# A change to a kernel

A Trainium2 kernel in Tile. Each change is traced through the code before it is run; then its result is given, and at the end why.

## The inputs

From the reference program:

~~~python
D_MODEL = 1024
BATCH = 1
SEQ = 2048
DEPTH = 1
CHUNK = 64
D_MIX = D_MODEL
D_MLSTM = D_MIX // 2
D_S5 = D_MIX - D_MLSTM
MLSTM_HEADS = 4
MLSTM_HEAD_DIM = D_MLSTM // MLSTM_HEADS
CONV_WIDTH = 4
S5_GROUP = 16
S5_GROUPS = D_S5 // S5_GROUP
S5_STATE = 64
PLE_DIM = 256
N_EXPERT_GROUPS = 4
EXPERTS_PER_GROUP = 8
N_EXPERTS = N_EXPERT_GROUPS * EXPERTS_PER_GROUP
TOP_K = 2
D_EXPERT = D_MODEL // 2
MOE_BLOCK = 128
D_IN = 3 * D_MLSTM + 2 * MLSTM_HEADS + D_S5
DEEPNORM_ALPHA = (2 * DEPTH) ** 0.25
DEEPNORM_BETA = (8 * DEPTH) ** -0.25
EPS = 1e-5
kernel_name = 'hybrid_mlstm_s5_hmoe_deepnorm'
_first_inputs = setup_inputs
_narrow_inputs = setup_inputs
~~~

The reference program's inputs, by name, type and shape:

~~~text
x: float32 [1, 2048, 1024]
p: float32 [1, 1, 2048, 256]
w_in: float32 [1, 1024, 2056]
conv_w: float32 [1, 4, 512]
conv_b: float32 [1, 512]
w_q: float32 [1, 4, 128, 128]
w_k: float32 [1, 4, 128, 128]
b_i: float32 [1, 4]
b_f: float32 [1, 4]
mh_g: float32 [1, 512]
lam_re: float32 [1, 32, 64]
lam_im: float32 [1, 32, 64]
log_dt: float32 [1, 32]
b_re: float32 [1, 32, 64, 16]
b_im: float32 [1, 32, 64, 16]
c_re: float32 [1, 32, 16, 64]
c_im: float32 [1, 32, 16, 64]
d_skip: float32 [1, 32, 16]
w_glu: float32 [1, 512, 512]
b_glu: float32 [1, 512]
s5_g: float32 [1, 512]
w_out: float32 [1, 1024, 1024]
ln1_g: float32 [1, 1024]
ln1_b: float32 [1, 1024]
w_grp: float32 [1, 1024, 4]
b_grp: float32 [1, 4]
w_rt: float32 [1, 1024, 32]
b_rt: float32 [1, 32]
w_eg: float32 [1, 32, 1024, 512]
w_eu: float32 [1, 32, 1024, 512]
w_ed: float32 [1, 32, 512, 1024]
ln2_g: float32 [1, 1024]
ln2_b: float32 [1, 1024]
w_pg: float32 [1, 1024, 1024]
b_pg: float32 [1, 1024]
w_pp: float32 [1, 256, 1024]
ple_g: float32 [1, 1024]
~~~

## The kernel

This version passes the check below. Parts that the changes do not touch are left out, as marked.

~~~python
from contextlib import ExitStack
import concourse.bass as bass
import concourse.tile as tile
from concourse import mybir
from concourse._compat import with_exitstack
F32 = mybir.dt.float32
F32R = mybir.dt.float32r
BF16 = mybir.dt.bfloat16
FP16 = mybir.dt.float16
I32 = mybir.dt.int32
AF = mybir.ActivationFunctionType
OP = mybir.AluOpType
AX = mybir.AxisListType
PSUM = bass.MemoryType.PSUM
DRAM = bass.MemoryType.DRAM
S = 2048
D = 1024
DM = 512
H = 4
DH = 128
NT = 16
E = 32
ALPHA = 2.0 ** 0.25
EPS = 1e-5
PI = 3.141592653589793
class K:
    pass
def psum(k, ctx, **bufs):
    k.pb = bufs
    k.psp = ctx.enter_context(k.tc.tile_pool(name="ps", bufs=1, reuse_waits="tile", space=PSUM))
def ptile(k, tag, shape):
    return k.psp.tile(shape, F32, name=tag, tag=tag, bufs=k.pb[tag])
def split(nc, k, hi, lo, src):
    nc.scalar.activation(hi, src, AF.Copy)
    nc.vector.tensor_tensor(lo, src, hi.bitcast(F32), OP.subtract)
def mm3(nc, ps, l, r, start, stop):
    nc.tensor.matmul(ps, lhsT=l[0], rhs=r[0], start=start, stop=False)
    nc.tensor.matmul(ps, lhsT=l[0], rhs=r[1], start=False, stop=False)
    nc.tensor.matmul(ps, lhsT=l[1], rhs=r[0], start=False, stop=stop)
def bcast_row(ap, n, parts=128):
    return bass.AP(tensor=ap.tensor, offset=ap.offset, ap=[[0, parts], [1, n]])
def weight_units(k, src, kcs, n, per, gain=None):
    nc = k.nc
    units = []
    for u in range(0, kcs, per):
        raw = k.sb.tile([128, per, n], F32, name="wraw", tag="R", bufs=2)
        w = k.sb.tile([128, 2, per, n], F32R, name="wsp", tag="H", bufs=4)
        units.append((raw, w, u))
    def emit():
        for raw, w, u in units:
            nc.sync.dma_start(raw, src[:, u:u + per, :])
            for j in range(per):
                if gain is None:
                    split(nc, k, w[:, 0, j], w[:, 1, j], raw[:, j])
                else:
                    gc = gain[:, u + j:u + j + 1]
                    nc.scalar.activation(w[:, 0, j], raw[:, j], AF.Copy, scale=gc)
                    nc.vector.scalar_tensor_tensor(w[:, 1, j], raw[:, j], gc, w[:, 0, j].bitcast(F32),
                                                   OP.mult, OP.subtract)
                yield
    def get(kc, a=0, b=n):
        w = units[kc // per][1]
        return w[:, 0, kc % per, a:b], w[:, 1, kc % per, a:b]
    return get, emit()
def drain(g):
    for _ in g:
        pass
def step(g, n=1):
    for _ in range(n):
        if next(g, StopIteration) is StopIteration:
            return False
    return True
def load_x(k, src, t):
    nc = k.nc
    raw = k.s5.tile([128, 8, 128], F32, name="xraw", tag="xrw", bufs=2)
    nc.sync.dma_start(raw, src[t])
    xs = k.s5.tile([128, 2, 8, 128], F32R, name="xsp", tag="xs", bufs=2)
    split(nc, k, xs[:, 0], xs[:, 1], raw)
    return xs
def proj_tile(k, xs, getw, pieces):
    nc = k.nc
    out = []
    for a, b in pieces:
        ps = ptile(k, "mm", [128, 512])
        for kc in range(8):
            mm3(nc, ps[:, 0:b - a], (xs[:, 0, kc], xs[:, 1, kc]), getw(kc, a, b), kc == 0, kc == 7)
        out.append(ps[:, 0:b - a])
    return out
def cmul(nc, eng, o_r, o_i, a_r, a_i, b_r, b_i, t):
    eng.tensor_tensor(t[0], a_r, b_r, OP.mult)
    eng.tensor_tensor(t[1], a_i, b_i, OP.mult)
    eng.tensor_tensor(t[2], a_r, b_i, OP.mult)
    eng.tensor_tensor(t[3], a_i, b_r, OP.mult)
    eng.tensor_tensor(o_r, t[0], t[1], OP.subtract)
    eng.tensor_tensor(o_i, t[2], t[3], OP.add)
def s5_prepare(k, ins):
    nc, sb = k.nc, k.s5
    v = nc.vector
    def small(name, n=16):
        return sb.tile([128, n], F32, name=name, bufs=1)
    prm = sb.tile([128, 3, 16], F32, name="s5prm", bufs=1)
    nc.scalar.dma_start(prm, ins["s5prm"])
    bre = sb.tile([128, 2, 16, 16], F32, name="s5b", bufs=1)
    nc.scalar.dma_start(bre, ins["s5b"])
    cre = k.s5c = sb.tile([128, 2, 16, 16], F32, name="s5c", bufs=1)
    nc.scalar.dma_start(cre, ins["s5c"])
    dcol = k.s5d = sb.tile([32, 16], F32, name="s5d", bufs=1)
    nc.scalar.dma_start(dcol, ins["s5d"])
    eye = k.s5eye = sb.tile([32, 16], F32, name="s5eye", bufs=1)
# ... lines 110 to 129 left out
    cs = sb.tile([128, 2, 16], F32, name="cs", bufs=1)
# ... lines 131 to 136 left out
    P = k.s5P = sb.tile([128, 2, 16, 17], F32, name="s5P", bufs=1)
    tmp = [sb.tile([128, 16, 8], F32, name=f"ptmp{i}", bufs=1) for i in range(4)]
# ... lines 139 to 149 left out
    for j in range(4):
        n = sb.tile([128, 2, 16], F32, name=f"cs{j}", bufs=1)
# ... lines 152 to 178 left out
    bb = k.s5bb = sb.tile([128, 2, 16, 16], F32, name="s5bb", bufs=1)
    t4 = [sb.tile([128, 16, 16], F32, name=f"btmp{i}", bufs=1) for i in range(4)]
    crb, cib = (a.unsqueeze(2).to_broadcast([128, 16, 16]) for a in (cr, ci))
    cmul(nc, v, bb[:, 0], bb[:, 1], crb, cib, bre[:, 0], bre[:, 1], t4)
    blk = k.s5blk = sb.tile([128, 2, 16, 32], F32, name="s5blk", bufs=1)
    v.memset(blk, 0.0)
    for g in range(2):
        pp = slice(64 * g, 64 * g + 64)
        v.tensor_copy(blk[pp, 0, :, 16 * g:16 * g + 16], bb[pp, 0])
        v.tensor_scalar(blk[pp, 1, :, 16 * g:16 * g + 16], bb[pp, 1], -1.0, None, OP.mult)
    yield
    ph = k.s5ph = sb.tile([128, 2, 16, 128], F32, name="s5ph", bufs=1)
# ... lines 191 to 195 left out
    while n < 127:
        m = min(n, 127 - n)
        if n == 1:
            t = [sb.tile([128, 16, 64], F32, name=f"pht{i}", tag="T4", bufs=8) for i in range(4)]
# ... lines 200 to 205 left out
def s5_tables(k, q, T):
    nc, sb = k.nc, k.s5
    pr = slice(2 * q, 2 * q + 2)
    P, bb, cc = k.s5P, k.s5bb, k.s5c
    shp = [128, 2, 16, 16]
    wt = sb.tile([128, 2, 2, 256], F32, name="wt", tag="T4", bufs=8)
    tmp = [sb.tile([128, 2, 17, 16], F32, name=f"tmp{i}", tag=f"s5tmp{i}", bufs=1) for i in range(4)]
    def pw(c, a, b):
        return P[:, c, pr, a:b].unsqueeze(3).to_broadcast([128, 2, b - a, 16])
    def ch(m, c, n):
        return m[:, c, pr, :].unsqueeze(2).to_broadcast([128, 2, n, 16])
# ... lines 217 to 220 left out
    T.w = sb.tile([128, 2, 2, 2, 128], F32, name="w", tag="T4", bufs=8)
    for a in range(2):
        ps = ptile(k, "tr", [128, 2, 2, 128])
        for kt in range(2):
            for c in range(2):
                nc.tensor.transpose(ps[:, kt, c], wt[:, c, a, 128 * kt:128 * kt + 128], k.ident)
        nc.scalar.activation(T.w[:, a], ps, AF.Copy)
        yield
    T.ca = sb.tile([128, 2, 2, 272], F32, name="ca", tag="T4", bufs=8)
# ... lines 230 to 232 left out
    gs = sb.tile([32, 2, 368], F32, name="gs", bufs=1)
    nc.vector.memset(gs[:, :, 0:112], 0.0)
    ps = ptile(k, "st", [128, 2, 256])
    for a in range(2):
        for c in range(2):
            nc.tensor.matmul(ps[0:32, a], lhsT=k.s5blk[:, c, 2 * q + a], rhs=T.ca[:, c, a, 0:256],
                             start=c == 0, stop=c == 1)
    nc.scalar.activation(gs[:, :, 112:368], ps[0:32], AF.Copy)
    yield
    for a in range(2):
# ... lines 243 to 246 left out
    T.tp = sb.tile([128, 2, 2, 256], F32, name="tp", tag="T4", bufs=8)
# ... lines 248 to 253 left out
def s5_main(k, q, T):
    nc, sb = k.nc, k.s5
    v = nc.vector
    z = sb.tile([128, 16, 64], F32, name="z", tag="T4", bufs=8)
    nc.sync.dma_start(z, k.zd[:, :, 64 * q:64 * q + 64])
    yield
    zg = sb.tile([128, 4, 256], F32, name="zg", tag="T4", bufs=8)
    nc.scalar.activation(zg.rearrange("p g (t c) -> p g t c", c=16),
                         z.rearrange("p t (g c) -> p g t c", c=16), AF.Copy)
    yield
    u = sb.tile([128, 4, 2, 128], F32, name="u", tag="T4", bufs=8)
    for a in range(2):
        ps = ptile(k, "tr", [128, 2, 2, 128])
        for g in range(2):
            for kt in range(2):
                gg = 2 * a + g
                nc.tensor.transpose(ps[:, g, kt], zg[:, gg, 128 * kt:128 * kt + 128], k.ident)
        nc.scalar.activation(u[:, 2 * a:2 * a + 2], ps, AF.Copy)
        yield
    L = sb.tile([128, 2, 2, 128], F32, name="L", bufs=1)
    for a in range(2):
        ps = ptile(k, "st", [128, 2, 128])
        for c in range(2):
            for g in range(2):
# ... lines 278 to 283 left out
    t = [sb.tile([128, 2, 128], F32, name=f"t{i}", bufs=1) for i in range(4)]
    X = sb.tile([128, 2, 2, 128], F32, name="X", bufs=1)
# ... lines 286 to 292 left out
    Y = sb.tile([128, 2, 2, 128], F32, name="Y", bufs=1)
# ... lines 294 to 298 left out
    S_ = sb.tile([128, 2, 2, 128], F32, name="S", bufs=1)
# ... lines 300 to 308 left out
    gy = sb.tile([128, 16, 64], F32, name="gy", tag="T4", bufs=8)
    ps = ptile(k, "yb", [128, 2, 2, 256])
    for a in range(2):
# ... lines 312 to 316 left out
        for c in range(2):
            for g in range(2):
                pp = slice(64 * g, 64 * g + 64)
                nc.tensor.matmul(ps[:, g, a], lhsT=S_[pp, c, a], rhs=T.ca[pp, c, a, 16:272],
                                 start=False, stop=c == 1)
# ... lines 322 to 328 left out
def s5_stream(k, ins):
    for _ in s5_prepare(k, ins):
        yield
    T = [K() for _ in range(8)]
# ... lines 333 to 346 left out
def phase1(k, ins):
    nc = k.nc
    with ExitStack() as ctx:
        psum(k, ctx, mm=2, tr=2, st=2, yb=1)
        k.s5 = ctx.enter_context(k.tc.tile_pool(name="s5", bufs=1, reuse_waits="tile"))
        get_us, ld = weight_units(k, ins["w_us"], 8, 512, 4)
# ... lines 353 to 357 left out
        for t in range(NT):
# ... lines 359 to 364 left out
            zt = k.s5.tile([128, 520], F32, name="ev", tag="ev", bufs=2)
            nc.scalar.activation(zt[:, 0:512], ps, AF.Copy)
            nc.sync.dma_start(k.zd[:, 15 - t, :], zt[:, 0:512])
            for _ in range(2):
                if not k.s5_ready:
                    step(s5)
            if t >= 8:
                step(ld_v)
        while not k.s5_ready:
            step(s5)
        drain(ld_v)
        get_o, ld_o = weight_units(k, ins["w_oif"], 8, 520, 4)
        for t in range(NT):
# ... lines 378 to 380 left out
            vt = k.s5.tile([128, 520], F32, name="ev", tag="ev", bufs=2)
            nc.scalar.activation(vt[:, 0:512], ps, AF.Copy)
            nc.sync.dma_start(k.vod[128 * t:128 * t + 128, 0:512], vt[:, 0:512])
            step(s5, 4)
            step(k.fill)
            if t >= 8:
                step(ld_o)
        drain(ld_o)
        for t in range(NT):
# ... lines 390 to 393 left out
            ot = k.s5.tile([128, 520], F32, name="ev", tag="ev", bufs=2)
            nc.scalar.activation(ot[:, 0:260], p0, AF.Tanh, scale=0.5)
            nc.scalar.activation(ot[:, 260:512], p1[:, 0:252], AF.Tanh, scale=0.5)
            nc.scalar.activation(ot[:, 512:520], p1[:, 252:260], AF.Copy)
            nc.sync.dma_start(k.vod[128 * t:128 * t + 128, 512:1024], ot[:, 0:512])
            nc.vector.tensor_copy(k.gates[:, :, t], ot[:, 512:520].rearrange("p (a h) -> p a h", a=2))
            step(s5, 4)
            step(k.fill)
        drain(s5)
        drain(k.fill)
def glu_pass(k, ins):
    nc, v = k.nc, k.nc.vector
    with ExitStack() as ctx:
        psum(k, ctx, mm=3, tr=3, st=2)
        p = ctx.enter_context(k.tc.tile_pool(name="glu", bufs=1, reuse_waits="tile"))
        get_w, ld = weight_units(k, ins["w_glu"], 4, 512, 4)
        bg = p.tile([128, 512], F32, name="bglu")
        nc.scalar.dma_start(bg, bcast_row(ins["b_glu"], 512))
        drain(ld)
        G, GT = {}, {}
        def load(t):
            G[t] = p.tile([128, 512], F32, name="g", bufs=4)
            nc.sync.dma_start(G[t], k.gyd[128 * t:128 * t + 128])
        def tr(t):
            ps = ptile(k, "tr", [128, 4, 128])
            for c in range(4):
                nc.tensor.transpose(ps[:, c], G[t][:, 128 * c:128 * c + 128], k.ident)
            GT[t] = p.tile([128, 2, 4, 128], F32R, name="gt", bufs=2)
            split(nc, k, GT[t][:, 0], GT[t][:, 1], ps)
        for t in range(3):
            load(t)
        tr(0)
        for t in range(NT):
            if t == 2:
# ... lines 428 to 430 left out
            if t + 1 < NT:
                tr(t + 1)
            ps = ptile(k, "mm", [128, 512])
            for c in range(4):
                mm3(nc, ps, (GT[t][:, 0, c], GT[t][:, 1, c]), get_w(c), c == 0, c == 3)
            zb = p.tile([128, 512], F32, name="zb", bufs=2)
            v.tensor_tensor(zb, ps, bg, OP.add)
            nc.scalar.activation(zb, zb, AF.Tanh, scale=0.5)
            s2 = p.tile([128, 512], F32, name="s2", bufs=2)
            v.scalar_tensor_tensor(s2, zb, 1.0, G[t], OP.add, OP.mult)
            sq = p.tile([128, 2], F32, name="sq", bufs=2)
            nc.scalar.activation(zb, s2, AF.Square, accum_out=sq[:, 0:1])
            v.tensor_scalar(sq[:, 0:1], sq[:, 0:1], 1.0 / 512, 4 * EPS, OP.mult, OP.add)
            nc.gpsimd.tensor_tensor(sq[:, 1:2], sq[:, 0:1], k.mhalf[:, 0:1], OP.pow)
            nc.scalar.activation(s2, s2, AF.Copy, scale=sq[:, 1:2])
            nc.sync.dma_start(k.ysd[128 * t:128 * t + 128], s2)
def gate_prep(k, ins, p):
    nc, v = k.nc, k.nc.vector
    def t(name, shape=(64, 128)):
        return p.tile(list(shape), F32, name=name)
    ps = ptile(k, "tr", [128, 2, 128])
    for c in range(2):
        nc.tensor.transpose(ps[0:64, c], k.gates[:, c].rearrange("p t h -> p (t h)"), k.ident)
    ig, fg, ea, u, l = t("ig"), t("fg"), t("ea"), t("u"), t("l")
    v.tensor_scalar(ig, ps[0:64, 0], k.bif[:, 0:1], None, OP.add)
# ... lines 456 to 476 left out
    v.tensor_tensor_scan(cm, zero, g, -3.0e38, OP.add, OP.max)
    pr = ptile(k, "st", [128, 2, 128])
    nc.tensor.transpose(pr[0:1, 0, 0:64], bc[:, 127:128], k.ident[0:64, 0:64])
    nc.tensor.transpose(pr[0:1, 1, 0:64], cm[:, 127:128], k.ident[0:64, 0:64])
    row = t("row", (1, 3, 17, 4))
    v.memset(row[:, 2, 0], 0.0)
# ... lines 483 to 487 left out
    mrow = row[:, 2, 0:16].rearrange("p a b -> p (a b)")
    pm = ptile(k, "st", [128, 2, 128])
    nc.tensor.matmul(pm[:, 0, 0:64], lhsT=one[0:1, :], rhs=mrow, start=True, stop=True)
    k.mprev = k.const.tile([128, 64], F32, name="mprev")
    v.tensor_copy(k.mprev, pm[:, 0, 0:64])
    pm2 = ptile(k, "st", [128, 2, 128])
    nc.tensor.matmul(pm2[0:64, 0, 0:1], lhsT=mrow, rhs=one[0:1, 0:1], start=True, stop=True)
    mc = t("mc", (64, 1))
# ... lines 496 to 499 left out
    nc.scalar.activation(bc, bc, AF.Exp, scale=-1.0)
    pt = ptile(k, "tr", [128, 2, 128])
    nc.tensor.transpose(pt[:, 0, 0:64], g, k.ident[0:64, 0:64])
    nc.tensor.transpose(pt[:, 1, 0:64], bc, k.ident[0:64, 0:64])
    k.gcol, k.encol = k.const.tile([128, 64], F32, name="gcol"), k.const.tile([128, 64], F32, name="encol")
    v.tensor_copy(k.gcol, pt[:, 0, 0:64])
    v.tensor_copy(k.encol, pt[:, 1, 0:64])
def mlstm_pass(k, ins):
    nc, v = k.nc, k.nc.vector
    with ExitStack() as ctx:
        psum(k, ctx, mm=4, tr=2, yb=1)
        p = ctx.enter_context(k.tc.tile_pool(name="ml", bufs=1, reuse_waits="tile"))
        get_um, ld = weight_units(k, ins["w_um"], 8, 512, 4)
        cw = p.tile([128, 5, 4], F32, name="cw")
        nc.scalar.dma_start(cw, ins["convp"])
        mask = p.tile([128, 128], F32, name="mask")
        nc.scalar.dma_start(mask, ins["c_mask"])
        wqr = p.tile([128, 8, 128], F32, name="wqr", tag="x3r", bufs=2)
        nc.scalar.dma_start(wqr, ins["w_qk"])
        wq = p.tile([128, 2, 8, 128], F32R, name="wq")
        split(nc, k, wq[:, 0], wq[:, 1], wqr)
        X, UM, Q, KT = {}, {}, {}, {}
        def load(g):
            X[g] = p.tile([128, 2, 8, 256], F32R, name="x3", bufs=2)
            for a in range(2):
                raw = p.tile([128, 8, 128], F32, name="x3r", tag="x3r", bufs=2)
                nc.sync.dma_start(raw, ins["xt"][2 * g + a])
                split(nc, k, X[g][:, 0, :, 128 * a:128 * a + 128], X[g][:, 1, :, 128 * a:128 * a + 128], raw)
        load(0)
        drain(ld)
        C = p.tile([128, H, 129], F32, name="C", bufs=2)
        v.memset(C, 0.0)
        VT = [p.tile([128, H, 129], F32, name=f"vt{i}") for i in range(2)]
        for i in range(2):
            v.memset(VT[i][:, :, 128:129], 1.0)
        def proj(g):
            UM[g] = p.tile([128, H, 259], F32, name="um", bufs=2)
            if g == 0:
                v.memset(UM[g][:, :, 0:3], 0.0)
            else:
                v.tensor_copy(UM[g][:, :, 0:3], UM[g - 1][:, :, 256:259])
            acc = p.tile([128, H, 256], F32, name="acc", bufs=1)
            for h in range(H):
                ps = ptile(k, "mm", [128, 512])
                for kc in range(8):
                    wh, wl = get_um(kc, 128 * h, 128 * h + 128)
                    mm3(nc, ps[:, 0:256], (wh, wl), (X[g][:, 0, kc], X[g][:, 1, kc]), kc == 0, kc == 7)
                nc.scalar.activation(UM[g][:, h, 3:259], ps[:, 0:256], AF.Copy)
                v.tensor_scalar(acc[:, h], UM[g][:, h, 3:259], cw[:, 3, h:h + 1], cw[:, 4, h:h + 1], OP.mult, OP.add)
                for j in range(3):
                    v.scalar_tensor_tensor(acc[:, h], UM[g][:, h, j:j + 256], cw[:, j, h:h + 1], acc[:, h],
                                           OP.mult, OP.add)
                yield
            c2 = p.tile([128, H, 256], F32, name="c2", bufs=1)
            nc.scalar.activation(c2, acc, AF.Tanh, scale=0.5)
            v.scalar_tensor_tensor(c2, c2, 1.0, acc, OP.add, OP.mult)
            cs = p.tile([128, 2, H, 256], F32R, name="cs3", bufs=1)
            split(nc, k, cs[:, 0], cs[:, 1], c2)
            yield
            Q[g] = p.tile([128, H, 256], F32, name="qT", bufs=2)
            KT[g] = p.tile([128, H, 256], F32, name="kT", bufs=2)
            for h in range(H):
                for a, dst, sc in ((0, Q[g], 0.5), (1, KT[g], 0.5 * DH ** -0.5)):
                    ps = ptile(k, "mm", [128, 512])
                    mm3(nc, ps[:, 0:256], (wq[:, 0, 4 * a + h], wq[:, 1, 4 * a + h]),
                        (cs[:, 0, h], cs[:, 1, h]), True, True)
                    nc.scalar.activation(dst[:, h], ps[:, 0:256], AF.Copy, scale=sc)
                yield
        def chunk(j):
# ... lines 569 to 574 left out
            th = p.tile([128, 512], F32, name="tho", bufs=2)
            nc.sync.dma_start(th, k.vod[t0:t0 + 128, 512:1024])
            MB = p.tile([128, H, 128], F32, name="MB", bufs=2)
# ... lines 578 to 580 left out
            IB = MB
            Dm = p.tile([128, H, 128], F32, name="Dm", bufs=2)
            nc.gpsimd.tensor_tensor(Dm, MB, mask.unsqueeze(1).to_broadcast([128, H, 128]), OP.add)
            for h in range(H):
                nc.scalar.activation(IB[:, h], MB[:, h], AF.Exp, scale=-1.0, bias=k.mprev[:, 4 * j + h:4 * j + h + 1])
            for h in range(H):
                nc.scalar.activation(Dm[:, h], Dm[:, h], AF.Exp, scale=-1.0, bias=k.gcol[:, 4 * j + h:4 * j + h + 1])
            psS = ptile(k, "tr", [128, H, 128])
            for h in range(H):
                nc.tensor.matmul(psS[:, h], lhsT=kT[:, h], rhs=qT[:, h], start=True, stop=True)
            psK = ptile(k, "tr", [128, H, 128])
            for h in range(H):
                nc.tensor.transpose(psK[:, h], kT[:, h], k.ident)
            yield
            qi = p.tile([128, H, 128], F32, name="qi", bufs=1)
            nc.gpsimd.tensor_tensor(qi, qT, IB, OP.mult)
            P = p.tile([128, H, 128], F32, name="P", bufs=1)
            v.tensor_tensor(P, psS, Dm, OP.mult)
            kn = p.tile([128, H, 128], F32, name="kn", bufs=1)
            for h in range(H):
                nc.scalar.activation(kn[:, h], psK[:, h], AF.Copy, scale=Dm[:, h, 127:128])
            Cs = p.tile([128, H, 129], F32, name="Cs", bufs=1)
            for h in range(H):
                nc.scalar.activation(Cs[:, h], C[:, h], AF.Copy, scale=IB[:, h, 127:128])
            yield
            psA = ptile(k, "yb", [128, H, 256])
# ... lines 607 to 610 left out
            d4 = p.tile([128, 8, H], F32, name="d4", bufs=2)
# ... lines 612 to 615 left out
            t1 = p.tile([128, H, 128], F32, name="t1", bufs=2)
# ... lines 617 to 621 left out
            C = p.tile([128, H, 129], F32, name="C", bufs=2)
            v.tensor_tensor(C, psC[:, :, 0:129], Cs, OP.add)
            yield
            st = p.tile([128, H, 6], F32, name="st6", bufs=2)
            mv = p.tile([128, H, 2], F32, name="mv", bufs=2)
            for h in range(H):
                v.bn_stats(st[:, h], t1[:, h])
            for h in range(H):
                v.bn_aggr(mv[:, h], st[:, h])
            v.tensor_tensor(d4[:, 2], mv[:, :, 1], d4[:, 1], OP.mult)
            v.tensor_tensor(d4[:, 2], d4[:, 2], d4[:, 1], OP.mult)
# ... lines 633 to 637 left out
            y = p.tile([128, H, 128], F32, name="y3", bufs=1)
            for h in range(H):
                nc.scalar.activation(y[:, h], t1[:, h], AF.Identity, scale=d4[:, 4, h:h + 1], bias=d4[:, 5, h:h + 1])
            nc.sync.dma_start(k.ymd[t0:t0 + 128], y.rearrange("p h d -> p (h d)"))
            yield
        def chunks(g):
            a, b = chunk(2 * g), chunk(2 * g + 1)
            step(a, 4)
            yield
            for x in (a, b):
                for _ in x:
                    yield
        drain(proj(0))
        for g in range(8):
            if g + 1 < 8:
                load(g + 1)
            gens = [chunks(g)]
            if g + 1 < 8:
                gens.append(proj(g + 1))
            while gens:
                for x in list(gens):
                    if not step(x):
                        gens.remove(x)
def bcast_tile(k, p, src, n, name):
    t = p.tile([128, n], F32, name=name)
    k.nc.scalar.dma_start(t, bcast_row(src, n))
    return t
def layer_norm(k, p, r, g, b, out):
    nc, v = k.nc, k.nc.vector
    st = p.tile([128, 2, 6], F32, name="lnst", bufs=2)
    for i in range(2):
        v.bn_stats(st[:, i], r[:, 512 * i:512 * i + 512])
    m = p.tile([128, 5], F32, name="lnm", bufs=2)
    v.bn_aggr(m[:, 0:2], st)
    v.tensor_scalar(m[:, 2:3], m[:, 1:2], EPS, None, OP.add)
    nc.gpsimd.tensor_tensor(m[:, 3:4], m[:, 2:3], k.mhalf[:, 0:1], OP.pow)
    v.scalar_tensor_tensor(m[:, 4:5], m[:, 0:1], -1.0, m[:, 3:4], OP.mult, OP.mult)
    nc.scalar.activation(r, r, AF.Identity, scale=m[:, 3:4], bias=m[:, 4:5])
    nc.gpsimd.tensor_tensor(r, r, g, OP.mult)
    v.tensor_tensor(out, r, b, OP.add)
def route_consts(k, ins, p):
    nc = k.nc
    k.lg = p.tile([128, NT, 36], F32, name="lg")
    k.oh = p.tile([128, 2, NT, E], BF16, name="oh")
    for n, w in (("rc", 76), ("tokid", NT), ("b128", 16), ("keep", 512), ("iota", 128), ("tri", 128)):
        t = p.tile([128, w], F32, name=n)
        nc.scalar.dma_start(t, ins["c_" + n])
        setattr(k, n, t)
    k.trib = p.tile([128, 128], BF16, name="trib")
    nc.vector.tensor_copy(k.trib, k.tri)
    k.onesb = p.tile([128, 128], BF16, name="onesb")
    nc.vector.memset(k.onesb, 1.0)
    k.ecol = p.tile([E, 1], BF16, name="ecol")
    nc.vector.tensor_copy(k.ecol, k.tokid[0:E, 0:1])
def out_pass(k, ins):
    nc, v = k.nc, k.nc.vector
    with ExitStack() as ctx:
        psum(k, ctx, mm=4, tr=3, st=1)
        p = ctx.enter_context(k.tc.tile_pool(name="op", bufs=1, reuse_waits="tile"))
        route_consts(k, ins, p)
        gain = p.tile([128, 8], F32, name="gain")
        nc.scalar.dma_start(gain, ins["gain"])
        get_w, ld = weight_units(k, ins["w_out"], 8, 1024, 2, gain)
        g1 = bcast_tile(k, p, ins["ln1_g"], 1024, "g1")
        b1 = bcast_tile(k, p, ins["ln1_b"], 1024, "b1")
        br = p.tile([36, 1], F32, name="br")
        nc.scalar.dma_start(br, ins["b_r"])
        wr = p.tile([128, 8, 36], F32, name="wr")
        nc.scalar.dma_start(wr, ins["w_r"])
        M, MT, XN, X1 = {}, {}, {}, {}
        def load(t):
            M[t] = p.tile([128, 1024], F32, name="mix", tag="mix", bufs=2)
            nc.sync.dma_start(M[t][:, 0:512], k.ymd[128 * t:128 * t + 128])
            nc.sync.dma_start(M[t][:, 512:1024], k.ysd[128 * t:128 * t + 128])
            XN[t] = p.tile([128, 1024], F32, name="xn", bufs=2)
            nc.sync.dma_start(XN[t], ins["x"][128 * t:128 * t + 128])
        def mixt(t):
            MT[t] = p.tile([128, 2, 8, 128], F32R, name="mt", tag="mt", bufs=2)
            for a in range(2):
                ps = ptile(k, "tr", [128, 4, 128])
                for c in range(4):
                    nc.tensor.transpose(ps[:, c], M[t][:, 512 * a + 128 * c:512 * a + 128 * c + 128], k.ident)
                split(nc, k, MT[t][:, 0, 4 * a:4 * a + 4], MT[t][:, 1, 4 * a:4 * a + 4], ps)
        def proj(t):
            r = p.tile([128, 1024], F32, name="r", tag="r", bufs=2)
            for a in range(2):
                ps = ptile(k, "mm", [128, 512])
                for kc in range(8):
                    mm3(nc, ps, (MT[t][:, 0, kc], MT[t][:, 1, kc]), get_w(kc, 512 * a, 512 * a + 512),
                        kc == 0, kc == 7)
                v.scalar_tensor_tensor(r[:, 512 * a:512 * a + 512], XN[t][:, 512 * a:512 * a + 512], ALPHA, ps,
                                       OP.mult, OP.add)
            X1[t] = p.tile([128, 1024], F32, name="x1", bufs=2)
            layer_norm(k, p, r, g1, b1, X1[t])
            nc.sync.dma_start(k.x1d[128 * t:128 * t + 128], X1[t])
        def logits(t):
            xT = p.tile([128, 8, 128], F32, name="x1T", bufs=2)
            for a in range(2):
                ps = ptile(k, "tr", [128, 4, 128])
                for c in range(4):
                    nc.tensor.transpose(ps[:, c], X1[t][:, 512 * a + 128 * c:512 * a + 128 * c + 128], k.ident)
                nc.scalar.activation(xT[:, 4 * a:4 * a + 4], ps, AF.Copy)
            ps = ptile(k, "st", [128, 512])
            for kc in range(8):
                nc.tensor.matmul(ps[0:36, 0:128], lhsT=wr[:, kc], rhs=xT[:, kc], start=kc == 0, stop=kc == 7)
            lt = p.tile([36, 128], F32, name="lgT", bufs=2)
            nc.scalar.activation(lt, ps[0:36, 0:128], AF.Identity, bias=br)
            ps = ptile(k, "tr", [128, 512])
            nc.tensor.transpose(ps[:, 0:36], lt, k.ident[0:36, 0:36])
            v.tensor_copy(k.lg[:, t], ps[:, 0:36])
        load(0)
        load(1)
        drain(ld)
        mixt(0)
        for t in range(NT):
            if t + 2 < NT:
                load(t + 2)
            if t + 1 < NT:
                mixt(t + 1)
            proj(t)
            if t:
                logits(t - 1)
            if t % 4 == 0 and t:
                route(k, p, t - 4, t)
        ple = ple_pass(k, ins, p)
        next(ple)
        logits(NT - 1)
        route(k, p, NT - 4, NT)
        dispatch(k, ins)
        drain(ple)
def route(k, p, a, b):
    nc, v = k.nc, k.nc.vector
    n = b - a
    def t(name, *s):
        return p.tile([128, n, *s], F32, name="rt_" + name, bufs=2)
    def bc(x, m):
        return x.unsqueeze(2).to_broadcast([128, n, m])
    def red(o, i, op):
        v.tensor_reduce(o, i, AX.X, op)
    def first(vals, top, w, m, name):
        s = t(name + "s", m)
        v.tensor_tensor(s, vals, bc(top, m), OP.is_equal)
        v.tensor_tensor(s, s, w.unsqueeze(1).to_broadcast([128, n, m]), OP.mult)
        r = t(name + "r")
        red(r, s, OP.max)
        o = t(name + "o", m)
        v.tensor_tensor(o, s, bc(r, m), OP.is_equal)
        return o
    w4, w8 = k.rc[:, 0:4], k.rc[:, 4:12]
    gl = k.lg[:, a:b, 0:4]
    mx, e = t("mx"), t("e", 4)
    red(mx, gl, OP.max)
    v.tensor_tensor(e, gl, bc(mx, 4), OP.subtract)
    nc.scalar.activation(e, e, AF.Exp)
    se, me = t("se"), t("me")
    red(se, e, OP.add)
    red(me, e, OP.max)
    og = first(e, me, w4, 4, "g")
    v.reciprocal(se, se)
    v.tensor_tensor(me, me, se, OP.mult)
    pr = t("pr", 4, 8)
    v.tensor_tensor(pr, k.lg[:, a:b, 4:36].rearrange("p n (g j) -> p n g j", g=4),
                    og.unsqueeze(3).to_broadcast([128, n, 4, 8]), OP.mult)
    ei = t("ei", 8)
    red(ei, pr.rearrange("p n g j -> p n j g"), OP.add)
    m1, m2 = t("m1"), t("m2")
    red(m1, ei, OP.max)
    o1 = first(ei, m1, w8, 8, "a")
    v.scalar_tensor_tensor(ei, o1, -3.0e38, ei, OP.mult, OP.add)
    red(m2, ei, OP.max)
    o2 = first(ei, m2, w8, 8, "b")
    v.tensor_tensor(m2, m2, m1, OP.subtract)
    nc.scalar.activation(m2, m2, AF.Exp)
    v.tensor_scalar(m1, m2, 1.0, None, OP.add)
    v.reciprocal(m1, m1)
    v.tensor_tensor(k.ew[:, 0, a:b], me, m1, OP.mult)
    v.tensor_tensor(k.ew[:, 1, a:b], k.ew[:, 0, a:b], m2, OP.mult)
    for i, o in enumerate((o1, o2)):
        v.tensor_tensor(k.oh[:, i, a:b].rearrange("p n (g j) -> p n g j", g=4),
                        og.unsqueeze(3).to_broadcast([128, n, 4, 8]),
                        o.unsqueeze(2).to_broadcast([128, n, 4, 8]), OP.mult)
CAP3, CAP2 = 4, 14
NSTAT = E + CAP2 + CAP3
NOVF = 26
NB = NSTAT + NOVF
def dispatch(k, ins):
    nc, v = k.nc, k.nc.vector
    with ExitStack() as ctx:
        p = ctx.enter_context(k.tc.tile_pool(name="dp", bufs=1, reuse_waits="tile"))
        def t(name, *s, dt=F32):
            return p.tile(list(s), dt, name="dp_" + name)
        ohs = t("ohs", 128, NT, E, dt=BF16)
        v.tensor_tensor(ohs, k.oh[:, 0], k.oh[:, 1], OP.add)
        flat = ohs.rearrange("p t e -> p (t e)")
        psT = ptile(k, "mm", [128, 512])
        nc.tensor.matmul(psT, lhsT=k.onesb, rhs=flat, start=True, stop=True)
        psL = ptile(k, "mm", [128, 512])
        nc.tensor.matmul(psL, lhsT=k.trib, rhs=flat, start=True, stop=True)
        tot = t("tot", 128, E, NT)
# ... lines 837 to 842 left out
        v.scalar_tensor_tensor(key, cnt, float(E), k.rc[:, 12:44], OP.mult, OP.add)
        pst = ptile(k, "st", [128, 512])
        nc.tensor.transpose(pst[0:E, 0:128], key, k.ident)
        kc = t("kc", E, 1)
        v.tensor_copy(kc, pst[0:E, 0:1])
        lt = t("lt", E, E, dt=BF16)
        v.tensor_scalar(lt, key[0:E], kc, None, OP.is_lt)
        gt = t("gt", E, E)
        v.tensor_scalar(gt, key[0:E], kc, None, OP.is_gt)
        pc = t("pc", E, 1)
        v.tensor_reduce(pc, gt, AX.X, OP.add)
        psp = ptile(k, "st", [128, 512])
        nc.tensor.matmul(psp[:, 0:E], lhsT=k.onesb[0:E], rhs=lt, start=True, stop=True)
        ohp = t("ohp", E, E, dt=BF16)
        v.tensor_scalar(ohp, k.iota[0:E, 0:E], pc, None, OP.is_equal)
        pse = ptile(k, "tr", [128, 512])
        nc.tensor.matmul(pse[0:1, 0:E], lhsT=k.ecol, rhs=ohp, start=True, stop=True)
        v.tensor_copy(k.eid[:, 0:E], pse[0:1, 0:E])
# ... lines 861 to 879 left out
        v.tensor_copy(ob[:, 1], oi)
        pso = ptile(k, "st", [128, 512])
        for i in range(2):
            nc.tensor.transpose(pso[0:E, 128 * i:128 * i + 128], ob[:, i], k.ident)
        oc = t("oc", E, 2)
        v.tensor_copy(oc, pso[0:E, 0:256:128])
        m0, m1 = t("m0", E, E), t("m1", E, E, dt=BF16)
        v.tensor_scalar(m0, k.iota[0:E, 0:E], oc[:, 0:1], None, OP.is_ge)
        v.scalar_tensor_tensor(m1, k.iota[0:E, 0:E], oc[:, 1:2], m0, OP.is_lt, OP.mult)
        psv = ptile(k, "tr", [128, 512])
        nc.tensor.matmul(psv[0:1, 0:E], lhsT=k.ecol, rhs=m1, start=True, stop=True)
        v.tensor_copy(k.eid[:, E:2 * E], psv[0:1, 0:E])
# ... lines 892 to 899 left out
        def bt(x):
            return x.unsqueeze(1).to_broadcast([128, NT, E])
        V = t("V", 128, NT, E)
# ... lines 903 to 915 left out
        v.scalar_tensor_tensor(rf, gf, -128.0, de, OP.mult, OP.add)
        psi = ptile(k, "mm", [128, 512])
        for i in range(2):
            for tt in range(NT):
                o1 = p.tile([128, 128], FP16, name="o1", bufs=3)
                v.tensor_scalar(o1, k.iota, rf[:, i, tt:tt + 1], None, OP.is_equal)
                o2 = p.tile([128, NB], FP16, name="o2", bufs=3)
# ... lines 923 to 925 left out
EUNITS = [("g", 0), ("g", 1), ("u", 0), ("u", 1), ("d", 0), ("d", 1)]
RING = 8
def expert_src(k, ins, reg, name, half):
    if name == "d":
        w = ins["w_ed"][bass.ds(reg, 1), 256 * half:256 * half + 256]
    else:
        w = ins["w_eg" if name == "g" else "w_eu"][bass.ds(reg, 1), 512 * half:512 * half + 512]
    return w.rearrange("o (k p) n -> p (o k) n", p=128)
def unit_tiles(k, name):
    shape = [2, 1024] if name == "d" else [4, 512]
    raw = k.hp.tile([128] + shape, F32, name="eraw", tag="R", bufs=3)
    w = k.hp.tile([128, 2] + shape, F32R, name="ew", tag="H", bufs=RING)
    return raw, w
def unit_get(units, name, kc, a, b):
    per = 2 if name == "d" else 4
    w = units[name, kc // per]
    return w[:, 0, kc % per, a:b], w[:, 1, kc % per, a:b]
def split_unit(k, w, raw, pool=False):
    nc = k.nc
    nc.scalar.activation(w[:, 0], raw, AF.Copy)
    eng = nc.gpsimd if pool else nc.vector
    eng.tensor_tensor(w[:, 1], raw, w[:, 0].bitcast(F32), OP.subtract)
class Block:
    def __init__(self, k, idx, units, dst):
        self.k, self.idx, self.units, self.dst = k, idx, units, dst
    def gather(self):
        k = self.k
        self.x = k.mp.tile([128, 1024], F32, name="xg", bufs=2)
        k.nc.gpsimd.indirect_dma_start(out=self.x, out_offset=None, in_=k.x1d,
                                       in_offset=bass.IndirectOffsetOnAxis(ap=self.idx, axis=0))
    def tr(self):
        k = self.k
        self.xt = k.mp.tile([128, 2, 8, 128], F32R, name="xt", bufs=2)
        transpose8(k, self.x, self.xt)
    def up(self, name):
        k = self.k
        ps = ptile(k, "mm", [128, 512])
        for kc in range(8):
            mm3(k.nc, ps, (self.xt[:, 0, kc], self.xt[:, 1, kc]), unit_get(self.units, name, kc, 0, 512),
                kc == 0, kc == 7)
        if name == "g":
            self.h = k.mp.tile([128, 512], F32, name="h", bufs=2)
            k.nc.scalar.activation(self.h, ps, AF.Silu)
        else:
            k.nc.vector.tensor_tensor(self.h, self.h, ps, OP.mult)
    def ht(self):
        k = self.k
        self.hT = k.mp.tile([128, 2, 4, 128], F32R, name="hT", bufs=2)
        ps = ptile(k, "tr", [128, 4, 128])
        for c in range(4):
            k.nc.tensor.transpose(ps[:, c], self.h[:, 128 * c:128 * c + 128], k.ident)
        split(k.nc, k, self.hT[:, 0], self.hT[:, 1], ps)
    def down(self):
        k = self.k
        y = k.mp.tile([128, 1024], F32, name="y", bufs=2)
        for a in range(2):
            ps = ptile(k, "yo", [128, 512])
            for kc in range(4):
                mm3(k.nc, ps, (self.hT[:, 0, kc], self.hT[:, 1, kc]),
                    unit_get(self.units, "d", kc, 512 * a, 512 * a + 512), kc == 0, kc == 3)
            k.nc.scalar.activation(y[:, 512 * a:512 * a + 512], ps, AF.Copy)
        k.nc.scalar.dma_start(self.dst, y)
def transpose8(k, x, xt):
    for a in range(2):
        ps = ptile(k, "tr", [128, 4, 128])
        for c in range(4):
            k.nc.tensor.transpose(ps[:, c], x[:, 512 * a + 128 * c:512 * a + 128 * c + 128], k.ident)
        split(k.nc, k, xt[:, 0, 4 * a:4 * a + 4], xt[:, 1, 4 * a:4 * a + 4], ps)
def overflow(k, ins):
# ... lines 995 to 997 left out
    with k.tc.For_i(0, n, 1) as i:
# ... lines 999 to 1005 left out
        ic = k.mp.tile([128, 1], I32, name="ic")
        nc.vector.tensor_copy(ic, k.idx[:, bass.ds(i + NSTAT, 1)])
        b = Block(k, ic, units, rows[bass.ds(i + NSTAT, 1)].rearrange("o p n -> p (o n)"))
        b.gather()
        b.tr()
        b.up("g")
        b.up("u")
        b.ht()
        b.down()
def ple_pass(k, ins, p):
    nc = k.nc
    raw = k.sb.tile([128, 2, 1024], F32, name="wraw", tag="R", bufs=2)
    nc.sync.dma_start(raw, ins["w_pp"])
    w = p.tile([128, 2, 2, 1024], F32R, name="wpp")
    split(nc, k, w[:, 0], w[:, 1], raw)
    P = []
    def load(g):
        r = p.tile([128, 4, 2, 128], F32, name="pr", tag="mix", bufs=2)
        nc.sync.dma_start(r, ins["pt"][4 * g:4 * g + 4].rearrange("t p k n -> p t k n"))
        P.append(p.tile([128, 2, 4, 2, 128], F32R, name="pt", tag="mt", bufs=2))
        split(nc, k, P[g][:, 0], P[g][:, 1], r)
    load(0)
    load(1)
    yield
    for t in range(NT):
        o = p.tile([128, 1024], F32, name="po", tag="r", bufs=2)
        g, j = t // 4, t % 4
        for a in range(2):
            ps = ptile(k, "mm", [128, 512])
            sl = slice(512 * a, 512 * a + 512)
            for kc in range(2):
                mm3(nc, ps, (P[g][:, 0, j, kc], P[g][:, 1, j, kc]), (w[:, 0, kc, sl], w[:, 1, kc, sl]),
                    kc == 0, kc == 1)
            nc.scalar.activation(o[:, sl], ps, AF.Copy)
        nc.scalar.dma_start(k.pled[128 * t:128 * t + 128], o)
        if j == 3 and g + 2 < 4:
            load(g + 2)
def experts(k, ins):
    nc = k.nc
    caps = [3] * CAP3 + [2] * (CAP2 - CAP3) + [1] * (E - CAP2)
    base = [sum(caps[:i]) for i in range(E)]
    order = []
    for i in range(CAP2):
        order += [i, CAP2 + i]
    order += list(range(2 * CAP2, E))
    overflow(k, ins)
    seq = []
    for p in order:
        u = {}
        for name, half in EUNITS:
            seq.append((p, name, half, u))
    units = {p: seq[6 * i][3] for i, p in enumerate(order)}
    raws, done = {}, 0
    regs = {}
    def issue(i):
        if i >= len(seq) or i in raws:
            return
        p, name, half, u = seq[i]
        if p not in regs:
            regs[p] = nc.sync.value_load(k.eid[0:1, p:p + 1], min_val=0, max_val=E - 1)
        raw = k.hp.tile([128, 2, 1024] if name == "d" else [128, 4, 512], F32, name="eraw", tag="R", bufs=3)
        nc.sync.dma_start(raw, expert_src(k, ins, regs[p], name, half))
        raws[i] = raw
    alive = [0]
    def wstep(n=1):
        nonlocal done
        for _ in range(n):
# ... lines 1073 to 1077 left out
            w = k.hp.tile([128, 2, 2, 1024] if name == "d" else [128, 2, 4, 512], F32R, name="ew", tag="H",
# ... lines 1079 to 1093 left out
    wstep(6)
    blocks[0].tr()
    wstep(2)
    for b in range(n + 1):
# ... lines 1098 to 1104 left out
        if b + 1 < n:
            blocks[b + 1].tr()
        if b < n:
            blocks[b].up("u")
# ... lines 1109 to 1118 left out
def final(k, ins, out):
    nc, v = k.nc, k.nc.vector
    with ExitStack() as ctx:
        psum(k, ctx, mm=4, tr=4)
        p = ctx.enter_context(k.tc.tile_pool(name="fin", bufs=1, reuse_waits="tile"))
        W = []
# ... lines 1125 to 1132 left out
        gp = bcast_tile(k, p, ins["ple_g"], 1024, "gp")
        Y, XN, PL, X2, XT = {}, {}, {}, {}, {}
        def load(t):
            yy = k.hp.tile([128, 2, 1024], F32, name="yy", tag="R", bufs=3)
            Y[t] = [yy[:, 0], yy[:, 1]]
            for i in range(2):
                y = Y[t][i]
                nc.gpsimd.indirect_dma_start(out=y, out_offset=None, in_=k.yb,
                                             in_offset=bass.IndirectOffsetOnAxis(ap=k.dest[:, i, t:t + 1], axis=0))
            XN[t] = p.tile([128, 1024], F32, name="xn", bufs=2)
            nc.sync.dma_start(XN[t], k.x1d[128 * t:128 * t + 128])
        def ln(t):
            y0, y1 = Y[t]
            nc.scalar.activation(y0, y0, AF.Copy, scale=k.ew[:, 0, t:t + 1])
            v.scalar_tensor_tensor(y0, y1, k.ew[:, 1, t:t + 1], y0, OP.mult, OP.add)
            v.scalar_tensor_tensor(y0, XN[t], ALPHA, y0, OP.mult, OP.add)
            X2[t] = p.tile([128, 1024], F32, name="x2", bufs=3)
            layer_norm(k, p, y0, g2, b2, X2[t])
        def tr(t):
            XT[t] = k.hp.tile([128, 2, 8, 128], F32R, name="xt2", tag="H", bufs=RING)
            transpose8(k, X2[t], XT[t])
        def gate(t):
            pl = p.tile([128, 1024], F32, name="pl", bufs=2)
            nc.sync.dma_start(pl, k.pled[128 * t:128 * t + 128])
            gt = p.tile([128, 1024], F32, name="gt", bufs=2)
            sq = p.tile([128, 2], F32, name="sq", bufs=2)
# ... lines 1159 to 1162 left out
            for a in range(2):
                ps = ptile(k, "mm", [128, 512])
                for kc in range(8):
                    w = W[kc // 2]
                    sl = slice(512 * a, 512 * a + 512)
                    mm3(nc, ps, (XT[t][:, 0, kc], XT[t][:, 1, kc]), (w[:, 0, kc % 2, sl], w[:, 1, kc % 2, sl]),
                        kc == 0, kc == 7)
                v.tensor_tensor(gt[:, sl], ps, bp[:, sl], OP.add)
            nc.scalar.activation(gt, gt, AF.Sigmoid)
            v.scalar_tensor_tensor(gt, pl, sq[:, 1:2], gt, OP.mult, OP.mult)
# ... lines 1173 to 1178 left out
        ln(1)
        tr(0)
        for t in range(NT):
            if t + 3 < NT:
                load(t + 3)
            if t + 1 < NT:
                tr(t + 1)
            if t + 2 < NT:
                ln(t + 2)
            gate(t)
def build(tc, ins, outs, dbg=()):
# ... lines 1190 to 1192 left out
    with ExitStack() as ctx:
        k.const = ctx.enter_context(tc.tile_pool(name="const", bufs=1, reuse_waits="tile"))
        k.dr = ctx.enter_context(tc.tile_pool(name="dr", bufs=1, reuse_waits="tile", space=DRAM))
        k.ident = k.const.tile([128, 128], F32, name="ident")
        nc.scalar.dma_start(k.ident, ins["c_ident"])
        k.bif = k.const.tile([64, 2], F32, name="bif")
        nc.scalar.dma_start(k.bif, ins["bif"])
        k.zd = k.dr.tile([128, 16, 512], F32, name="zd")
        k.gd = k.dr.tile([8, 2, 2, 16, 368], F32, name="gd")
        k.gyd = k.dr.tile([S, 512], F32, name="gyd")
        k.vod = k.dr.tile([S, 1024], F32, name="vod")
        with ExitStack() as c1:
            k.sb = c1.enter_context(tc.tile_pool(name="sb", bufs=1, reuse_waits="tile"))
            k.gates = k.const.tile([128, 2, NT, 4], F32, name="gates")
            k.ysd = k.dr.tile([S, 512], F32, name="ysd")
            k.ymd = k.dr.tile([S, 512], F32, name="ymd")
            k.md = k.dr.tile([64, 128], F32, name="md")
            k.mhalf = k.const.tile([128, 16], F32, name="mhalf")
            nc.vector.memset(k.mhalf, -0.5)
            k.yb = k.dr.tile([NB * 128, D], F32, name="yb")
            zero = k.const.tile([128, 1, 128], F32, name="zero")
            nc.vector.memset(zero, 0.0)
            def fill():
                for g in range(NOVF):
                    r = k.yb[128 * (NSTAT + g):128 * (NSTAT + g) + 128]
                    nc.sync.dma_start(r.rearrange("p (a n) -> p a n", a=8), zero.to_broadcast([128, 8, 128]))
                    yield
# ... lines 1220 to 1223 left out
            k.pled = k.dr.tile([S, D], F32, name="pled")
            k.x1d = k.dr.tile([S, D], F32, name="x1d")
            cst = k.const
            k.ew = cst.tile([128, 2, NT], F32, name="ew")
            k.dest = cst.tile([128, 2, NT], I32, name="dest")
            k.idx = cst.tile([128, NB], I32, name="idx")
            k.eid = cst.tile([1, 2 * E], I32, name="eid")
            k.nov = cst.tile([1, 1], I32, name="nov")
            out_pass(k, ins)
        with ExitStack() as c2:
            k.hp = c2.enter_context(tc.tile_pool(name="hp", bufs=1, reuse_waits="tile"))
            with ExitStack() as c3:
                k.mp = c3.enter_context(tc.tile_pool(name="mp", bufs=1, reuse_waits="tile"))
                psum(k, c3, mm=3, tr=3, yo=2)
                experts(k, ins)
            final(k, ins, outs["out"])
        for name in dbg:
            nc.sync.dma_start(outs["d_" + name], getattr(k, name))
def layout(d):
# ... lines 1243 to 1246 left out
    def kp(w):
        return c(w.reshape(-1, 128, w.shape[-1]).transpose(1, 0, 2))
# ... lines 1249 to 1256 left out
    def pl(m):
        return m.reshape(16, 128, *m.shape[2:]).swapaxes(0, 1)
# ... lines 1259 to 1263 left out
    a["bif"] = c(np.tile(np.stack([d["b_i"][0], d["b_f"][0]], 1), (16, 1)))
# ... lines 1265 to 1276 left out
    a["c_rc"] = c(np.tile(rc, (128, 1)))
    a["c_tokid"] = (np.arange(NT)[None, :] * 128 + np.arange(128)[:, None]).astype(f)
    a["c_b128"] = c(np.tile(np.arange(16) * 128, (128, 1)).astype(f))
    a["c_keep"] = c(np.tile((np.arange(512) % NT != 0), (128, 1)).astype(f))
    a["c_iota"] = c(np.tile(np.arange(128), (128, 1)).astype(f))
# ... lines 1282 to 1289 left out
    a["c_eye32"] = c(np.tile(np.eye(16, dtype=np.float32), (2, 1)))
    return a
_INS = ["x", "p", "w_in", "conv_w", "conv_b", "w_q", "w_k", "b_i", "b_f", "mh_g", "lam_re", "lam_im", "log_dt",
        "b_re", "b_im", "c_re", "c_im", "d_skip", "w_glu", "b_glu", "s5_g", "w_out", "ln1_g", "ln1_b",
        "w_grp", "b_grp", "w_rt", "b_rt", "w_eg", "w_eu", "w_ed", "ln2_g", "ln2_b", "w_pg", "b_pg", "w_pp", "ple_g"]
def kernel(**inputs):
# ... lines 1296 to 1300 left out
    ins = {n[3:]: nc.dram_tensor(n, a.shape, mybir.dt.from_np(a.dtype), kind="ExternalInput").ap()
           for n, a in arrays.items()}
    out = nc.dram_tensor("out_0", (S, D), F32, kind="ExternalOutput").ap()
# ... lines 1304 to 1308 left out
~~~

## The check

Each version is built for the chip and then run in the instruction-level simulator with its race detector on. The run must end, and the outputs must be finite and agree with the reference within bounds. A version can fail by a data race, a semaphore race, a deadlock, NaN or inf, wrong values, a read of memory that it has not written, or a refusal by the build. The simulator fills memory that was never written with NaN and refuses most reads of bytes that still belong to an earlier tile. Tile gives a tile its slot at its first write; tiles of one tag take their slots in the order in which the code first writes them, while other ready work may be reordered; a deadlock over slots is found when the kernel is built.

## Change 1, to the kernel above

~~~diff
--- before.py
+++ after.py
@@ -718,33 +718,38 @@
                 for c in range(4):
                     nc.tensor.transpose(ps[:, c], M[t][:, 512 * a + 128 * c:512 * a + 128 * c + 128], k.ident)
                 split(nc, k, MT[t][:, 0, 4 * a:4 * a + 4], MT[t][:, 1, 4 * a:4 * a + 4], ps)
-        def proj(t):
-            r = p.tile([128, 1024], F32, name="r", tag="r", bufs=2)
-            for a in range(2):
-                ps = ptile(k, "mm", [128, 512])
-                for kc in range(8):
-                    mm3(nc, ps, (MT[t][:, 0, kc], MT[t][:, 1, kc]), get_w(kc, 512 * a, 512 * a + 512),
-                        kc == 0, kc == 7)
-                v.scalar_tensor_tensor(r[:, 512 * a:512 * a + 512], XN[t][:, 512 * a:512 * a + 512], ALPHA, ps,
-                                       OP.mult, OP.add)
-            X1[t] = p.tile([128, 1024], F32, name="x1", bufs=2)
-            layer_norm(k, p, r, g1, b1, X1[t])
-            nc.sync.dma_start(k.x1d[128 * t:128 * t + 128], X1[t])
-        def logits(t):
-            xT = p.tile([128, 8, 128], F32, name="x1T", bufs=2)
+        R, XT, LT = {}, {}, {}
+        def proj(t, a):
+            if a == 0:
+                R[t] = p.tile([128, 1024], F32, name="r", tag="r", bufs=2)
+            sl = slice(512 * a, 512 * a + 512)
+            ps = ptile(k, "mm", [128, 512])
+            for kc in range(8):
+                mm3(nc, ps, (MT[t][:, 0, kc], MT[t][:, 1, kc]), get_w(kc, 512 * a, 512 * a + 512), kc == 0, kc == 7)
+            v.scalar_tensor_tensor(R[t][:, sl], XN[t][:, sl], ALPHA, ps, OP.mult, OP.add)
+            if a == 1:
+                X1[t] = p.tile([128, 1024], F32, name="x1", bufs=2)
+                layer_norm(k, p, R[t], g1, b1, X1[t])
+                nc.sync.dma_start(k.x1d[128 * t:128 * t + 128], X1[t])
+        def xtr(t):
+            XT[t] = p.tile([128, 8, 128], F32, name="x1T", bufs=2)
             for a in range(2):
                 ps = ptile(k, "tr", [128, 4, 128])
                 for c in range(4):
                     nc.tensor.transpose(ps[:, c], X1[t][:, 512 * a + 128 * c:512 * a + 128 * c + 128], k.ident)
-                nc.scalar.activation(xT[:, 4 * a:4 * a + 4], ps, AF.Copy)
+                nc.scalar.activation(XT[t][:, 4 * a:4 * a + 4], ps, AF.Copy)
+        def logits(t):
             ps = ptile(k, "st", [128, 512])
             for kc in range(8):
-                nc.tensor.matmul(ps[0:36, 0:128], lhsT=wr[:, kc], rhs=xT[:, kc], start=kc == 0, stop=kc == 7)
-            lt = p.tile([36, 128], F32, name="lgT", bufs=2)
-            nc.scalar.activation(lt, ps[0:36, 0:128], AF.Identity, bias=br)
-            ps = ptile(k, "tr", [128, 512])
-            nc.tensor.transpose(ps[:, 0:36], lt, k.ident[0:36, 0:36])
-            v.tensor_copy(k.lg[:, t], ps[:, 0:36])
+                nc.tensor.matmul(ps[0:36, 0:128], lhsT=wr[:, kc], rhs=XT[t][:, kc], start=kc == 0, stop=kc == 7)
+            LT[t] = p.tile([36, 128], F32, name="lgT", bufs=6)
+            nc.scalar.activation(LT[t], ps[0:36, 0:128], AF.Identity, bias=br)
+        def router(a):
+            ps = ptile(k, "st", [128, 4, 128])
+            for j in range(4):
+                nc.tensor.transpose(ps[:, j, 0:36], LT[a + j], k.ident[0:36, 0:36])
+            v.tensor_copy(k.lg[:, a:a + 4], ps[:, :, 0:36])
+            route(k, p, a, a + 4)
         load(0)
         load(1)
         drain(ld)
@@ -754,15 +759,20 @@
                 load(t + 2)
             if t + 1 < NT:
                 mixt(t + 1)
-            proj(t)
+            proj(t, 0)
+            if t:
+                xtr(t - 1)
+            proj(t, 1)
             if t:
                 logits(t - 1)
-            if t % 4 == 0 and t:
-                route(k, p, t - 4, t)
+            if t % 4 == 1 and t > 4:
+                router(t - 5)
         ple = ple_pass(k, ins, p)
         next(ple)
+        xtr(NT - 1)
         logits(NT - 1)
-        route(k, p, NT - 4, NT)
+        step(ple, 7)
+        router(NT - 4)
         dispatch(k, ins)
         drain(ple)
 def route(k, p, a, b):
@@ -1040,6 +1050,7 @@
         nc.scalar.dma_start(k.pled[128 * t:128 * t + 128], o)
         if j == 3 and g + 2 < 4:
             load(g + 2)
+        yield
 def experts(k, ins):
     nc = k.nc
     caps = [3] * CAP3 + [2] * (CAP2 - CAP3) + [1] * (E - CAP2)
~~~

### Trace

1. The diff, hunk by hunk.
 - `proj(t)` becomes `proj(t, a)`: `R[t]` (tag `r`, 2 slots) is made at a = 0; one `mm` bank per call; layer norm, `X1[t]` and the store run at a = 1.
 - `xtr(t)` takes over the transposes into `XT[t]` (`x1T`, 2 slots), through two `tr` banks.
 - `logits(t)` keeps the eight matmuls (`st`, 1 bank) and leaves the result in `LT[t]` (`lgT`, now 6 slots). Its own transpose and copy are removed.
 - `router(a)` makes four transposes in one `st` bank, one copy to `k.lg[:, a:a+4]`, then calls `route`.
 - The loop runs `proj(t,0)`, `xtr(t-1)`, `proj(t,1)`, `logits(t-1)`, and `router(t-5)` at t = 5, 9, 13.
 - The tail runs `xtr(15)`, `logits(15)`, `step(ple, 7)`, `router(12)`, `dispatch`, `drain(ple)`.
 - `ple_pass` gains a `yield` per trip.

2. `proj`. Does `R[t]` reach the layer norm complete? The a = 0 call writes columns 0:512 and the a = 1 call writes 512:1024, both through `R[t][:, sl]`, and `layer_norm` follows the second. Each `ps` is [128, 512] F32, 2048 bytes, one bank, with `kc == 0` starting and `kc == 7` stopping its group. The two groups are in different `mm` tiles, so one group's start cannot clear the other's bits. The vector op has one PSUM input (`ps`) and two SBUF tensors in total, out included, which respects the one-PSUM-input limit. Each half is written before its first read.

3. Slots of `r`, `x1` and `xn`. Trip 0 writes `R[0]`, then `X1[0]`. Trip 1 writes `R[1]`, runs `xtr(0)` on `X1[0]`, then writes `X1[1]`. Trip 2 writes `R[2]` into `R[0]`'s slot, whose last reader was the end of trip 0's layer norm; `X1[2]` takes `X1[0]`'s slot, whose readers are the trip-0 store and `xtr(0)`. Both come earlier in the code.
 Could `load(t + 2)` close a cycle, since it stands before `proj(t)` and `xn` has two slots? At t = 0, `XN[2]` needs the slot of `XN[0]`, which both halves of `proj(0, ·)` read. Those halves need `MT[0]`, `XN[0]`, the weights, and slots of `mm`, `r` and `x1`; none depends on `XN[2]`. The waiting load is not ready while the projections are ready work, so they go ahead. `xtr(t-1)` between the halves needs only `X1[t-1]`, `tr` banks and an `x1T` slot, so it adds no edge back to the load. At t = 13, `load(15)` is the last and has the same shape.

4. `mt` and `mix`. `mixt(t+1)` writes `MT[t+1]` into the slot of `MT[t-1]`, last read by `proj(t-1, 1)` in the previous trip. `M[t+2]` reuses `M[t]`, read by `mixt(t)` one trip earlier. No reader moved behind its successor's write.

5. `xtr` and `logits`. `XT[t]` is filled by two Copies, chunks 0:4 and 4:8, before `logits(t)` reads chunks 0 to 7. Trip t calls `xtr(t-1)` and then `logits(t-1)`, so at most one `XT` is pending at a time. At the end `xtr(15)` precedes `logits(15)`. The names `XT`, `R` and `LT` are local dictionaries; `final` makes its own `XT`.

6. `lgT` in six slots. Does a router call come too late for a slot? At t = 5, `logits(4)` has just written the fifth tile, LT[0..4], and `router(0)` reads 0 to 3. Trips 6 to 9 write LT[5..8]; together with LT[4] that is five unread, and `router(4)` reads 4 to 7. At t = 13 LT[8..12] are live and `router(8)` reads 8 to 11. The tail adds 13, 14 and 15, so LT[12..15] are four. The peak of five fits in six.

7. Coverage of `k.lg`. The calls are `router(0)`, `router(4)`, `router(8)` and `router(12)`. Columns 0 to 15 are each written once, and `route(k, p, a, a + 4)` reads exactly those four after the copy. `k.oh` and `k.ew` are therefore full when `dispatch` begins. `route` always sees n = 4, as it did before, so its tile shapes are unchanged.

8. The router's bank. [128, 4, 128] F32 is 2048 bytes, exactly one `st` bank. Transpose j writes `ps[:, j, 0:36]` from `LT[a+j]`, shape [36, 128] with a [36, 36] identity, giving [128, 36]. Do four transposes in one bank destroy each other? The Trainium skill's PSUM page says a start clears the written bits and leaves the data, and that four transposes packed into one bank are fine because nothing accumulates. All four are on TensorE at one row position, starting at partition 0. The copy reads `ps[:, :, 0:36]`, 4 × 36 columns and all written; columns 36:128 are not touched. Output and input are both [128, 4, 36] F32. VectorE reading PSUM is legal.

9. One `st` slot. At t = 5, `logits(4)`'s bank is freed by the Identity activation into `LT[4]`; `router(0)` then takes the bank, and its copy frees it for `logits(5)`. The transposes need `LT[0..3]`, which come from earlier `st` tiles. The chain runs one way. The same holds in the tail: `logits(15)`, then `router(12)`, then the `pst` tile of `dispatch`.

10. The stepped `ple`. `next(ple)` stops at the first `yield`, after `load(0)` and `load(1)`. `step(ple, 7)` runs t = 0 to 6. Does `load(2)`, inside trip t = 3, wait on anything later? Its `pt` tile takes `P[0]`'s `mt` slot, read in trips 0 to 3, all earlier in the code. Its raw `mix` slot was freed by the split of `load(0)`. `drain(ple)` resumes at t = 7, where `load(3)` takes `P[1]`'s slot after trips 4 to 7. The new `yield` sits in the `for` body after the `if`, so `load` still runs before it. All 16 stores to `k.pled` occur.

11. `po` and `mm` around `dispatch`. `po` shares tag `r`; `R[14]` and `R[15]` are finished with before `po`. Each `mm` tile in `ple` is freed by its own Copy, so none is held open over the yield. Trip 6's `o` is held only until its store, which nothing in `dispatch` feeds. Parts of `dispatch` are left out; the printed `psT`, `psL` and `psi` follow in code order and need no later `ple` tile.

12. Space. `lgT` grows from 2 × 512 to 6 × 512 bytes, 2048 bytes more per partition. `dispatch`'s pool is partly unseen, so no full total can be formed; the visible `sb` pool (83200 bytes) and `op` pool (about 95 KB plus small `route` tiles) leave room of over 20 KiB below the usable SBUF for it.

13. Weighing. No fault was found in shapes, slots, banks or coverage. The riskiest new access is the router's late read of `LT[a + j]` through the single `st` bank; `LT[t] = p.tile([36, 128], F32, name="lgT", bufs=6)` covers the peak of five, and the order `logits`, then `router` closes the bank. The remaining doubt is the unprinted space of `dispatch`. The forecast is a pass.

Verdict before the run: it passes the check (chance of passing: 92 in 100).

### Result

The version passed the check.

## Why change 1 passed

A near version deadlocked:

~~~text
DeadlockException: Deadlock detected!
Tile st_7651 (needed by I-7652, InstMatmult from kernel.py::750) is waiting for a slot of tag 'st' (without tag= or offset=, a tile's tag is its name) of pool 'ps' (bufs=1); all of that tag's slots are held by st_7640.
Tile lgT_7649 (needed by I-7650, InstActivation from kernel.py::746) is waiting for a slot of tag 'lgT' (without tag= or offset=, a tile's tag is its name) of pool 'op' (bufs=4); all of that tag's slots are held by lgT_7209, lgT_7319, lgT_7429, lgT_7539.
[cut]
~~~

From that version to this one:

~~~diff
--- before.py
+++ after.py
@@ -743,5 +743,5 @@
             for kc in range(8):
                 nc.tensor.matmul(ps[0:36, 0:128], lhsT=wr[:, kc], rhs=XT[t][:, kc], start=kc == 0, stop=kc == 7)
-            LT[t] = p.tile([36, 128], F32, name="lgT", bufs=4)
+            LT[t] = p.tile([36, 128], F32, name="lgT", bufs=6)
             nc.scalar.activation(LT[t], ps[0:36, 0:128], AF.Identity, bias=br)
         def router(a):
@@ -772,4 +772,5 @@
         xtr(NT - 1)
         logits(NT - 1)
+        step(ple, 7)
         router(NT - 4)
         dispatch(k, ins)
@@ -1050,4 +1051,5 @@
         if j == 3 and g + 2 < 4:
             load(g + 2)
+        yield
 def experts(k, ins):
     nc = k.nc
~~~

The easiest place to break was the fifth logits tile. `if t % 4 == 1 and t > 4:` first calls `router(t - 5)` at t = 5, after `logits(4)` in the same trip. `LT[0]` to `LT[3]` are still unread then, because only the router's transposes read them, so `LT[4]` needs a fifth slot. `name="lgT", bufs=6` supplies it, with one to spare. The same five are needed at t = 9 and t = 13; the tail needs four.

The near version had `bufs=4`, and its message gives the cycle. `lgT_7649`, wanted by the Activation I-7650, waits while four earlier tiles hold every slot. That Activation is what would empty `st_7640`, so the router's first transpose, I-7652, cannot get `st_7651`. The four `lgT` tiles are likely `LT[0]` to `LT[3]`, whose readers are those transposes; the message gives no loop index.

The message shows the rule: a tile waits until a slot of its tag is released. A first write standing before those releases in the code closes a cycle when the work that would release them waits in turn on that write, as the router's transposes do here through the single `st` bank. The single `st` bank is unchanged: with a free `lgT` slot, the Activation empties it and the router takes it next. The other edits, `step(ple, 7)` and the `yield`, add nothing to that cycle.

The trace in hindsight. The forecast was right. Step 6 decided it by counting a peak of five `lgT` tiles against six slots; step 9 followed the `st` bank the other way. Together they are the two edges of the near version's cycle. One false detail: step 6 says "The tail adds 13, 14 and 15", but `logits(13)` and `logits(14)` run in trips 14 and 15, and only `logits(15)` runs in the tail; the four live tiles stand.

Step 11 and step 12 rested on left-out lines of `dispatch`. The pass settles the space doubt for this build, and that the stepped `ple` builds and runs beside `dispatch` in the simulator. A chip run is not run.

To carry over. When a batched reader is called after the producer of the next batch's first tile, count that tile too: a batch of four here needs five slots, and a single shared PSUM bank turns a shortage into a cycle.
